# Reworked start of the hybrid attention layer: first modulation column by direct matmuls, PE fillers tied to arriving data, and a new order for the bias line and early weight work

A Trainium2 kernel in Tile, reviewed for correctness before it was run.

## The reference

~~~python
import math
import jax, jax.numpy as jnp
from jax import lax
import numpy as np
D_MODEL = 1024
BATCH = 1
SEQ = 512
DEPTH = 1
HEAD_DIM = 64
D_MIX = D_MODEL
A_HEADS = D_MIX // 2 // HEAD_DIM
A_KV = A_HEADS // 4
B_HEADS = D_MIX // 2 // HEAD_DIM
B_KV = B_HEADS // 4
D_A = A_HEADS * HEAD_DIM
D_B = B_HEADS * HEAD_DIM
KV_A = A_KV * HEAD_DIM
KV_B = B_KV * HEAD_DIM
N_HEADS_TOTAL = A_HEADS + B_HEADS
SWA_WINDOW = 128
ATTN_BLOCK = 128
CMP_LEN = 32
CMP_STRIDE = 16
CMP_HIDDEN = 256
SEL_LEN = 64
SEL_TOPK = 16
NSA_WINDOW = 512
NSA_Q_CHUNK = 32
N_NSA_BRANCHES = 3
N_BUCKETS = 32
MAX_DISTANCE = 128
FORCE_BONUS = 1e4
EPS = 1e-6
PROJ_SIZES = (D_A, KV_A, KV_A, D_A,
              D_B, KV_B, KV_B, KV_B, KV_B, KV_B, KV_B, D_B, B_HEADS * N_NSA_BRANCHES)
D_PROJ = sum(PROJ_SIZES)
kernel_name = "hybrid_swa_sink_nsa_adaln_block"
def _split_points():
    pts, acc = [], 0
    for s in PROJ_SIZES[:-1]:
        acc += s
        pts.append(acc)
    return pts
def rms_norm(x, gain):
    xf = x.astype(jnp.float32)
    y = xf * lax.rsqrt(jnp.mean(xf * xf, -1, keepdims=True) + EPS)
    return (y * gain.astype(jnp.float32)).astype(x.dtype)
def qk_norm(t, gain):
    tf = t.astype(jnp.float32)
    return tf * lax.rsqrt(jnp.mean(tf * tf, -1, keepdims=True) + EPS) * gain.astype(jnp.float32)
def t5_bucket(dist):
    n = jnp.maximum(dist, 0)
    max_exact = N_BUCKETS // 2
    nf = jnp.maximum(n, 1).astype(jnp.float32)
    large = max_exact + (jnp.log(nf / max_exact) / math.log(MAX_DISTANCE / max_exact)
                         * (N_BUCKETS - max_exact)).astype(jnp.int32)
    large = jnp.minimum(large, N_BUCKETS - 1)
    return jnp.where(n < max_exact, n, large)
def masked_softmax(logits, mask, sink=None):
    z = jnp.where(mask, logits, -jnp.inf)
    m = jnp.max(z, -1, keepdims=True)
    if sink is not None:
        m = jnp.maximum(m, sink)
    m = jnp.where(jnp.isfinite(m), m, 0.0)
    e = jnp.where(mask, jnp.exp(z - m), 0.0)
    denom = jnp.sum(e, -1, keepdims=True)
    if sink is not None:
        denom = denom + jnp.exp(sink - m)
    return e / jnp.maximum(denom, 1e-30)
def banded_gqa(q, k, v, window, head_bias, sinks):
    Bn, S, H, D = q.shape
    G = k.shape[2]
    R = H // G
    nblk = S // ATTN_BLOCK
    span = window + ATTN_BLOCK
    kp = jnp.pad(k.astype(jnp.float32), ((0, 0), (window, 0), (0, 0), (0, 0)))
    vp = jnp.pad(v.astype(jnp.float32), ((0, 0), (window, 0), (0, 0), (0, 0)))
    qb = q.reshape(Bn, nblk, ATTN_BLOCK, G, R, D).transpose(1, 0, 2, 3, 4, 5)
    hb = head_bias.astype(jnp.float32)
    sink = None if sinks is None else sinks.astype(jnp.float32).reshape(G, R, 1, 1)
    q_off = jnp.arange(ATTN_BLOCK)
    k_off = jnp.arange(span)
    def block(args):
        qi, i = args
        start = i * ATTN_BLOCK
        kb = lax.dynamic_slice_in_dim(kp, start, span, axis=1)
        vb = lax.dynamic_slice_in_dim(vp, start, span, axis=1)
        t = start + q_off
        s = start - window + k_off
        dist = t[:, None] - s[None, :]
        mask = (dist >= 0) & (dist < window) & (s[None, :] >= 0)
        bias = hb[t5_bucket(dist)].reshape(ATTN_BLOCK, span, G, R).transpose(2, 3, 0, 1)
        logits = jnp.einsum('btgrd,bsgd->bgrts', qi, kb) + bias
        p = masked_softmax(logits, mask, sink)
        return jnp.einsum('bgrts,bsgd->btgrd', p, vb)
    out = lax.map(block, (qb, jnp.arange(nblk)))
    return out.transpose(1, 0, 2, 3, 4, 5).reshape(Bn, S, H, D)
def compress_blocks(t, pos, w1, w2):
    Bn, S, G, D = t.shape
    nc = (S - CMP_LEN) // CMP_STRIDE + 1
    idx = jnp.arange(nc)[:, None] * CMP_STRIDE + jnp.arange(CMP_LEN)[None, :]
    blocks = t[:, idx] + pos[None, None, :, None, :]
    flat = blocks.transpose(0, 1, 3, 2, 4).reshape(Bn, nc, G, CMP_LEN * D)
    return jax.nn.silu(flat @ w1) @ w2
def nsa_cmp_sel(q, k_cmp, v_cmp, k_sel, v_sel, head_bias):
    Bn, S, H, D = q.shape
    G = k_sel.shape[2]
    R = H // G
    nc = k_cmp.shape[1]
    ns = S // SEL_LEN
    topk = min(SEL_TOPK, ns)
    qc_len = NSA_Q_CHUNK
    nch = S // qc_len
    kc = k_cmp.astype(jnp.float32)
    vc = v_cmp.astype(jnp.float32)
    ks_b = k_sel.astype(jnp.float32).reshape(Bn, ns, SEL_LEN, G, D).transpose(0, 3, 1, 2, 4)
    vs_b = v_sel.astype(jnp.float32).reshape(Bn, ns, SEL_LEN, G, D).transpose(0, 3, 1, 2, 4)
    c_lo = jnp.arange(nc) * CMP_STRIDE
    c_end = c_lo + CMP_LEN - 1
    s_lo = jnp.arange(ns) * SEL_LEN
    overlap = jnp.clip(jnp.minimum(c_lo[:, None] + CMP_LEN, s_lo[None, :] + SEL_LEN)
                       - jnp.maximum(c_lo[:, None], s_lo[None, :]), 0, None).astype(jnp.float32) / CMP_LEN
    tbl = head_bias.astype(jnp.float32).reshape(N_BUCKETS, G, R).transpose(1, 0, 2)
    g_idx = jnp.arange(G)[None, :, None, None]
    blk = jnp.arange(ns)
    gather = jax.vmap(jax.vmap(lambda kb, ix: kb[ix]))
    qch = q.reshape(Bn, nch, qc_len, G, R, D).transpose(1, 0, 2, 3, 4, 5)
    def chunk(args):
        qi, i = args
        t = i * qc_len + jnp.arange(qc_len)
        logits_c = jnp.einsum('btgrd,bngd->bgrtn', qi, kc)
        p_c = masked_softmax(logits_c, c_end[None, :] <= t[:, None])
        o_cmp = jnp.einsum('bgrtn,bngd->btgrd', p_c, vc)
        imp = jnp.einsum('bgrtn,nj->bgtj', p_c, overlap)
        cur = t // SEL_LEN
        valid = blk[None, :] <= cur[:, None]
        forced = (blk[None, :] == 0) | (blk[None, :] == cur[:, None]) | (blk[None, :] == cur[:, None] - 1)
        score = jnp.where(valid, imp + jnp.where(forced, FORCE_BONUS, 0.0), -jnp.inf)
        _, sel = lax.top_k(score, topk)
        kg = gather(ks_b, sel).reshape(Bn, G, qc_len, topk * SEL_LEN, D)
        vg = gather(vs_b, sel).reshape(Bn, G, qc_len, topk * SEL_LEN, D)
        spos = (sel[..., None] * SEL_LEN + jnp.arange(SEL_LEN)).reshape(Bn, G, qc_len, topk * SEL_LEN)
        dist = t[None, None, :, None] - spos
        bias = tbl[g_idx, t5_bucket(dist)].transpose(0, 1, 4, 2, 3)
        logits_s = jnp.einsum('btgrd,bgtld->bgrtl', qi, kg) + bias
        p_s = masked_softmax(logits_s, (dist >= 0)[:, :, None])
        o_sel = jnp.einsum('bgrtl,bgtld->btgrd', p_s, vg)
        return o_cmp, o_sel
    o_cmp, o_sel = lax.map(chunk, (qch, jnp.arange(nch)))
    o_cmp = o_cmp.transpose(1, 0, 2, 3, 4, 5).reshape(Bn, S, H, D)
    o_sel = o_sel.transpose(1, 0, 2, 3, 4, 5).reshape(Bn, S, H, D)
    return o_cmp, o_sel
def hybrid_layer(x, c, w_ada, b_ada, norm_gain, w_in, b_nsa_gate, q_gain_a, k_gain_a, sinks,
                 q_gain_b, k_gain_cmp, k_gain_sel, k_gain_win, cmp_pos_k, cmp_pos_v,
                 w_cmp_k1, w_cmp_k2, w_cmp_v1, w_cmp_v2, w_out, rel_bias):
    Bn, S, _ = x.shape
    qscale = HEAD_DIM ** -0.5
    mod = jax.nn.silu(c) @ w_ada + b_ada
    shift, scale, gate = jnp.split(mod, 3, axis=-1)
    h = rms_norm(x, norm_gain) * (1 + scale[:, None, :]) + shift[:, None, :]
    proj = h @ w_in
    (q_a, k_a, v_a, z_a, q_b, kc, vc, ks, vs, kw, vw, z_b, g_b) = jnp.split(proj, _split_points(), axis=-1)
    heads = lambda t, n: t.reshape(Bn, S, n, HEAD_DIM)
    qa = qk_norm(heads(q_a, A_HEADS), q_gain_a) * qscale
    ka = qk_norm(heads(k_a, A_KV), k_gain_a)
    o_a = banded_gqa(qa, ka, heads(v_a, A_KV), SWA_WINDOW, rel_bias[:, :A_HEADS], sinks)
    bias_b = rel_bias[:, A_HEADS:]
    qb = qk_norm(heads(q_b, B_HEADS), q_gain_b) * qscale
    k_cmp = qk_norm(compress_blocks(heads(kc, B_KV), cmp_pos_k, w_cmp_k1, w_cmp_k2), k_gain_cmp)
    v_cmp = compress_blocks(heads(vc, B_KV), cmp_pos_v, w_cmp_v1, w_cmp_v2)
    k_sel = qk_norm(heads(ks, B_KV), k_gain_sel)
    k_win = qk_norm(heads(kw, B_KV), k_gain_win)
    o_cmp, o_sel = nsa_cmp_sel(qb, k_cmp, v_cmp, k_sel, heads(vs, B_KV), bias_b)
    o_win = banded_gqa(qb, k_win, heads(vw, B_KV), NSA_WINDOW, bias_b, None)
    gb = jax.nn.sigmoid((g_b + b_nsa_gate).astype(jnp.float32)).reshape(Bn, S, B_HEADS, N_NSA_BRANCHES, 1)
    o_b = gb[..., 0, :] * o_cmp + gb[..., 1, :] * o_sel + gb[..., 2, :] * o_win
    y = jnp.concatenate([o_a.reshape(Bn, S, D_A) * jax.nn.silu(z_a.astype(jnp.float32)),
                         o_b.reshape(Bn, S, D_B) * jax.nn.silu(z_b.astype(jnp.float32))], axis=-1)
    out = y.astype(x.dtype) @ w_out
    return x + gate[:, None, :] * out
def setup_inputs(seed: int = 0) -> dict:
    key = jax.random.key(seed)
    ks = jax.random.split(key, 24)
    nrm = lambda k, shape, s: jax.random.normal(k, shape, jnp.float32) * s
    gain = lambda k, shape: 1.0 + 0.1 * jax.random.normal(k, shape, jnp.float32)
    L = DEPTH
    return {
        "x": nrm(ks[0], (BATCH, SEQ, D_MODEL), 1.0),
        "c": nrm(ks[1], (BATCH, D_MODEL), 1.0),
        "w_ada": nrm(ks[2], (L, D_MODEL, 3 * D_MODEL), 0.5 * D_MODEL ** -0.5),
        "b_ada": nrm(ks[3], (L, 3 * D_MODEL), 0.01),
        "norm_gain": gain(ks[4], (L, D_MODEL)),
        "w_in": nrm(ks[5], (L, D_MODEL, D_PROJ), D_MODEL ** -0.5),
        "b_nsa_gate": nrm(ks[6], (L, B_HEADS * N_NSA_BRANCHES), 0.1),
        "q_gain_a": gain(ks[7], (L, HEAD_DIM)),
        "k_gain_a": gain(ks[8], (L, HEAD_DIM)),
        "sinks": nrm(ks[9], (L, A_HEADS), 1.0),
        "q_gain_b": gain(ks[10], (L, HEAD_DIM)),
        "k_gain_cmp": gain(ks[11], (L, HEAD_DIM)),
        "k_gain_sel": gain(ks[12], (L, HEAD_DIM)),
        "k_gain_win": gain(ks[13], (L, HEAD_DIM)),
        "cmp_pos_k": nrm(ks[14], (L, CMP_LEN, HEAD_DIM), 0.5),
        "cmp_pos_v": nrm(ks[15], (L, CMP_LEN, HEAD_DIM), 0.5),
        "w_cmp_k1": nrm(ks[16], (L, CMP_LEN * HEAD_DIM, CMP_HIDDEN), (CMP_LEN * HEAD_DIM) ** -0.5),
        "w_cmp_k2": nrm(ks[17], (L, CMP_HIDDEN, HEAD_DIM), CMP_HIDDEN ** -0.5),
        "w_cmp_v1": nrm(ks[18], (L, CMP_LEN * HEAD_DIM, CMP_HIDDEN), (CMP_LEN * HEAD_DIM) ** -0.5),
        "w_cmp_v2": nrm(ks[19], (L, CMP_HIDDEN, HEAD_DIM), CMP_HIDDEN ** -0.5),
        "w_out": nrm(ks[20], (L, D_MIX, D_MODEL), D_MIX ** -0.5),
        "rel_bias": nrm(ks[21], (N_BUCKETS, N_HEADS_TOTAL), 0.5),
    }
def reference(x, c, w_ada, b_ada, norm_gain, w_in, b_nsa_gate, q_gain_a, k_gain_a, sinks,
              q_gain_b, k_gain_cmp, k_gain_sel, k_gain_win, cmp_pos_k, cmp_pos_v,
              w_cmp_k1, w_cmp_k2, w_cmp_v1, w_cmp_v2, w_out, rel_bias):
    for l in range(DEPTH):
        x = hybrid_layer(x, c, w_ada[l], b_ada[l], norm_gain[l], w_in[l], b_nsa_gate[l],
                         q_gain_a[l], k_gain_a[l], sinks[l], q_gain_b[l], k_gain_cmp[l],
                         k_gain_sel[l], k_gain_win[l], cmp_pos_k[l], cmp_pos_v[l],
                         w_cmp_k1[l], w_cmp_k2[l], w_cmp_v1[l], w_cmp_v2[l], w_out[l], rel_bias)
    return x
_drawn_inputs = setup_inputs
def setup_inputs(seed=0):
    import zlib
    import numpy as np
    out = dict(_drawn_inputs(seed))
    spreads = {}
    factors = {'b_ada': 8.0,
     'norm_gain': 5.675,
     'b_nsa_gate': 8.0,
     'q_gain_a': 8.0,
     'k_gain_a': 8.0,
     'sinks': 40.15,
     'q_gain_b': 8.0,
     'k_gain_cmp': 8.0,
     'k_gain_sel': 8.0,
     'k_gain_win': 8.0,
     'cmp_pos_k': 8.0,
     'cmp_pos_v': 2.705,
     'w_cmp_k1': 5.355,
     'w_cmp_k2': 5.53,
     'rel_bias': 3.987}
    for name, (base, spread) in spreads.items():
        noise = np.random.default_rng([zlib.crc32(name.encode()), seed]).standard_normal(out[name].shape)
        drawn = base * np.exp(spread * noise) if base else spread * noise
        out[name] = __import__('jax').numpy.asarray(drawn.astype(out[name].dtype))
    for name, factor in factors.items():
        out[name] = (out[name] * factor).astype(out[name].dtype)
    return out
~~~

## The kernel before

This version passed the check below.

Parts that the change does not touch are left out, as marked.

~~~python
from contextlib import ExitStack, contextmanager
import numpy as np
import concourse.bass as bass
import concourse.tile as tile
from concourse import mybir
from concourse._compat import with_exitstack
F32 = mybir.dt.float32
F32R = mybir.dt.float32r
I32 = mybir.dt.int32
BF16 = mybir.dt.bfloat16
AF = mybir.ActivationFunctionType
OP = mybir.AluOpType
AX = mybir.AxisListType
PSUM = bass.MemoryType.PSUM
DRAM = bass.MemoryType.DRAM
S, D, HD, NB = 512, 1024, 64, 4
EPS = 1e-6
BIG = 1e30
MAGIC, NEWTON = 0x5F1FFFF9, (0.703952253, 2.38924456)
BUCKET_STARTS = [0, 1, 2, 3, 4, 5, 6, 7, 8, 9, 10, 11, 12, 13, 14, 15, 16, 19, 21, 24, 27, 31, 35, 40,
                 46, 52, 59, 67, 77, 87, 99, 113]
LINE = 640
GW = 280
AHEAD = 6
NT2 = 40
WAIT_L, WAIT_M = 4, (0, 8)
PER_A, PER_B = 3.6, (3.5, 1.6, 7)
NEAR = 256
ND = (20, 2, 2, 3, 4)
NR = 4
LW = 4
PE_MODS = 2
def rev(ap):
    dims = [list(e) for e in ap.ap]
    step, n = dims[-1]
    dims[-1] = [-step, n]
    return bass.AP(tensor=ap.tensor, offset=ap.offset + step * (n - 1), ap=dims)
class Stream:
    def __init__(self, gen):
        self.gen, self.done, self.debt = gen, False, 0.0
    def adv(self, us):
        self.debt += us
        while not self.done and self.debt > 0:
            try:
                self.debt -= next(self.gen)
            except StopIteration:
                self.done = True
    def drain(self):
        self.adv(1e9)
@contextmanager
def in_order(tc, after=(), only=None):
# ... lines 52 to 56 left out
    for i in tc.nc.cur_bb.bb.instructions[n:]:
        if only and i.engine != only:
            continue
        if i.engine in last:
            tc.add_manual_dep(i, last[i.engine].name, info, reason="in_order")
        last[i.engine] = i
@with_exitstack
def hybrid_layer_kernel(ctx, tc, A, out):
    nc = tc.nc
    PE, DVE, ACT, POOL, SP = nc.tensor, nc.vector, nc.scalar, nc.gpsimd, nc.sync
    dram = ctx.enter_context(tc.tile_pool(name="dram", bufs=1, space=DRAM))
    con = ctx.enter_context(tc.tile_pool(name="con", bufs=1))
    t2 = ctx.enter_context(tc.tile_pool(name="t2", bufs=NT2))
    rawp = ctx.enter_context(tc.tile_pool(name="rawp", bufs=5))
    pw = ctx.enter_context(tc.tile_pool(name="pw", bufs=4))
    sm = ctx.enter_context(tc.tile_pool(name="sm", bufs=2))
    def T2(dt, name):
        return t2.tile([128, S], dt, name=name, tag="t2")
    def rsqrt(v, n):
        y = sm.tile([128, n], F32, name="n_y")
        t = sm.tile([128, n], F32, name="n_t")
        DVE.tensor_scalar(y.bitcast(I32), v.bitcast(I32), -0.5, float(MAGIC), op0=OP.mult, op1=OP.add)
        DVE.tensor_tensor(t, y, y, op=OP.mult)
        DVE.scalar_tensor_tensor(t, t, -0.375 * NEWTON[0], v, op0=OP.mult, op1=OP.mult)
        DVE.scalar_tensor_tensor(y, t, 0.375 * NEWTON[0] * NEWTON[1], y, op0=OP.add, op1=OP.mult)
        DVE.tensor_tensor(t, y, y, op=OP.mult)
        DVE.scalar_tensor_tensor(t, t, 64.0 / 9.0, v, op0=OP.mult, op1=OP.mult)
        DVE.scalar_tensor_tensor(t, t, -10.0 / 3.0, t, op0=OP.add, op1=OP.mult)
        DVE.scalar_tensor_tensor(y, t, 5.0, y, op0=OP.add, op1=OP.mult)
        return y
    first = con.tile([128, 168], F32, name="first")
    cT, prm, ident = first[:, 0:8], first[:, 8:40], first[:, 40:168]
    rest = con.tile([128, 960], F32, name="rest")
# ... lines 90 to 95 left out
    ones = con.tile([128, 1], F32, name="ones")
    DVE.memset(ones, 1.0)
    hh = [T2(F32R, f"hh{k}") for k in range(8)]
    hl = [T2(F32R, f"hl{k}") for k in range(8)]
    scrow = con.tile([128, D], F32, name="scrow")
    gate = con.tile([128, 8], F32, name="gate")
    line_d = dram.tile([2, 8, LINE], F32, name="line_d")
    kg = con.tile([128, 4, HD], F32, name="kg")
    nsink = con.tile([128, 8], F32, name="nsink")
    sc_col = con.tile([128, 8], F32, name="sc_col")
    prm1 = con.tile([128, 8], F32, name="prm1")
    prmg = con.tile([128, 16], F32, name="prmg")
    va = con.tile([128, NB, 128], F32, name="va")
    vs = con.tile([128, NB, 128], F32, name="vs")
    vw = con.tile([128, NB, 128], F32, name="vw")
    gsig = con.tile([128, NB, 24], F32, name="gsig")
    grev = con.tile([128, NB, 24], F32, name="grev")
# ... lines 113 to 117 left out
    def load_next():
        if pending:
            g, h = pending.pop(0)
            t = rawp.tile([128, 4, GW], F32, name="raw")
            if g[:4] == "gate":
                raws[g, h] = t.rearrange("p a b -> p (a b)")[:, 0:D]
            else:
                raws[g, h] = t[:, :, 0:A["w_" + g].shape[3]]
            SP.dma_start(raws[g, h], A["w_" + g][h])
    COL = ("kv_cmp", "z_a0", "z_a1", "z_b0", "z_b1", "o0", "o1", "o2", "o3")
    split_list = [(g, p) for g in ("kv_cmp", "kv_sel", "kv_win_g", "q_b0", "q_b1", "z_a0", "z_a1", "z_b0", "z_b1",
# ... lines 129 to 131 left out
    def split(g, p):
        if g in COL:
            src = raws[g, p % 2][:, :, 128 * (p // 2):128 * (p // 2) + 128]
        else:
            src = raws[g, p // 2][:, 2 * (p % 2):2 * (p % 2) + 2, :]
        sh = [src.shape[1], src.shape[2]]
        view = lambda t: t[:, 0:sh[0] * sh[1]].rearrange("p (k n) -> p k n", k=sh[0])
        wh = view(pw.tile([128, 2 * GW], F32R, name="wh"))
        wl = view(pw.tile([128, 2 * GW], F32R, name="wl"))
        ACT.activation(wh, src, AF.Copy)
        DVE.tensor_tensor(wl, src, wh.bitcast(F32), op=OP.subtract)
        pieces[g, p] = (wh, wl)
        if p == 3 or (p == (2 if g in COL else 1)):
            load_next()
    def split_to(g, p, ahead):
        while split_done[0] < min(len(split_list), split_pos[g, p] + ahead + 1):
            n, q = split_list[split_done[0]]
            if not all((n, h) in raws for h in ((0, 1) if n in COL else (q // 2,))):
                break
            split(n, q)
            split_done[0] += 1
    st = ExitStack()
    stp = st.enter_context(tc.tile_pool(name="stp", bufs=1))
    ps_pj = ctx.enter_context(tc.tile_pool(name="ps_pj", bufs=2, space=PSUM))
    spb = st.enter_context(tc.tile_pool(name="spb", bufs=1, space=PSUM))
    xTp = stp.tile([128, 8, S], F32, name="xTp")
    xT = [xTp[:, k] for k in range(8)]
    ada, wst = {}, {}
    ada_ring = stp.tile([128, NR, 2 * D], F32, name="ada_ring")
    wst_ring = stp.tile([128, NR, 768], F32, name="wst_ring")
    def load_ada(k):
        t = ada_ring[:, k % NR]
        if k < PE_MODS:
            ada[k] = t.rearrange("p (a b c) -> p a b c", a=8, b=2)
            for e in range(2):
                SP.dma_start(ada[k][:, 4 * e:4 * e + 4], A["w_ada_cols"][k][:, 4 * e:4 * e + 4])
        else:
            ada[k] = t.rearrange("p (a b) -> p a b", a=2)
            for e in range(2):
                SP.dma_start(ada[k][:, e], A["w_ada_rows"][k - PE_MODS][:, e])
    def load_wst(k):
        wst[k] = wst_ring[:, k % NR]
        SP.dma_start(wst[k], A["w_qkv_a"][k])
    scz = con.tile([128, 8, 32], F32, name="scz")
    macc = {}
    AB = con.tile([128, 8, 2], F32, name="AB")
    def mod_rows(k):
        for e, (factor, start) in enumerate(((0.5, prm[:, k:k + 1]), (prmg[:, 8 + k:9 + k], prmg[:, k:k + 1]))):
            DVE.tensor_tensor_reduce(out=ada[k][:, e], in0=ada[k][:, e], in1=scrow, scale=factor, scalar=start,
                                     op0=OP.mult, op1=OP.add, accum_out=AB[:, k, 1 - e:2 - e])
    def mod_pe(k):
        pm = ps_pj.tile([128, 512], F32, name="pj")[:, 0:256]
        for j in range(8):
            c = j % 4
            PE.matmul(pm[32 * c:32 * c + 32, :], scz[:, j, :], ada[k][:, j].rearrange("p a b -> p (a b)"),
                      start=j < 4, stop=j >= 4, skip_group_check=True)
        macc[k] = stp.tile([128, 2, 128], F32, name="macc0", bufs=2)
        ACT.activation(macc[k].rearrange("p a b -> p (a b)"), pm, AF.Copy)
    pj_q = [spb.tile([128, 512], F32, name=f"sq{tb}") for tb in range(4)]
    pj_kv = [spb.tile([128, 2, 256], F32, name=f"skv{p}") for p in range(2)]
    line_raw = rawp.tile([128, 4, GW], F32, name="raw").rearrange("p a b -> p (a b)")
    lsb = line_raw[:, 0:LINE]
    bl = line_raw[0:33, LINE:LINE + NEAR + 40]
    hf, y, ws = {}, {}, {}
    pcs = {}
    def mod_col(k):
        pc = pcs[k] = ps_pj.tile([128, 512], F32, name="pj")
        for s in range(2):
            PE.matmul(pc[:, s:s + 1], macc[k][:, s, :], ones, start=True, stop=True)
    def mod_ab(k):
        pc = pcs.pop(k)
        DVE.tensor_tensor(AB[:, k, 1:2], pc[:, 0:1], prm[:, k:k + 1], op=OP.add)
        DVE.scalar_tensor_tensor(AB[:, k, 0:1], pc[:, 1:2], prm1[:, k:k + 1], prm[:, 24 + k:25 + k],
                                 op0=OP.add, op1=OP.mult)
    def weights_high(k):
        ws[k] = (stp.tile([128, 768], F32R, name="swh", bufs=3), stp.tile([128, 768], F32R, name="swl", bufs=3))
        ACT.activation(ws[k][0], wst[k], AF.Copy)
    def weights_low(k):
        DVE.tensor_tensor(ws[k][1], wst[k], ws[k][0].bitcast(F32), op=OP.subtract)
    def scaled(k, by, parts=(slice(0, S),)):
        y[k] = xT[k]
        for c in parts:
            DVE.tensor_tensor(y[k][:, c], xT[k][:, c], by[:, c], op=OP.mult)
    def h_high(k, parts=(slice(0, S),)):
        hf[k] = T2(F32, "hf")
        for t in (hh[k], hf[k]):
            for c in parts:
                ACT.activation(t[:, c], y[k][:, c], AF.Identity, bias=AB[:, k, 1:2], scale=AB[:, k, 0:1])
    def h_low(k):
        DVE.tensor_tensor(hl[k], hf[k], hh[k].bitcast(F32), op=OP.subtract)
    def first_proj(k, n):
        h, w = ((hh[k], ws[k][0]), (hh[k], ws[k][1]), (hl[k], ws[k][0]))[n]
        f, l = k == 0 and n == 0, k == 7 and n == 2
        for tb in range(NB):
            lt = h[:, tb * 128:(tb + 1) * 128]
            PE.matmul(pj_q[tb], lt, w[:, 0:512], start=f, stop=l, skip_group_check=True)
            PE.matmul(pj_kv[tb // 2][:, tb % 2, :], lt, w[:, 512:768], start=f and tb % 2 == 0, stop=l,
                      skip_group_check=True)
    with in_order(tc) as begun:
        zero = con.tile([128, 512], BF16, name="zero")
        DVE.memset(zero, 0.0)
        DVE.memset(ada_ring[:, 0, 0:1], 0.0)
        DVE.memset(wst_ring[:, 0, 0:1], 0.0)
        POOL.memset(lsb[0:8, 0:LINE - NEAR], BIG)
        for k in range(8):
            SP.dma_start(xT[k], A["xT"][k])
        SP.dma_start(first, A["first"])
        SP.dma_start(bl, A["bias"])
        for k in range(NR):
            load_ada(k)
            load_wst(k)
            if k == 0:
                src = A["c"]
                SP.dma_start(scrow, bass.AP(tensor=src.tensor, offset=src.offset, ap=[[0, 128], [1, D]]))
        SP.dma_start(rest, A["rest"])
        DVE.memset(scz, 0.0)
        def dummies(n):
            for _ in range(n):
                PE.matmul(pj_kv[0].rearrange("p a b -> p (a b)"), zero[:, 0:128], zero, start=True, stop=True)
        dummies(ND[0])
        halves = [slice(0, 256), slice(256, 512)]
        pr = ps_pj.tile([128, 512], F32, name="pj")
        pl = pj_q[1][0:40, 0:NEAR]
        th = con.tile([128, 8], F32, name="th")
        for k in range(8):
            sq = stp.tile([128, S], F32, name="sacc") if k == 4 else T2(F32, "sq")
            if k % 4 == 0:
                sacc = sq
            for c in (halves if k == 7 else [slice(0, S)]):
                ACT.activation(sq[:, c], xT[k][:, c], AF.Square)
                if k % 4:
                    DVE.tensor_tensor(sacc[:, c], sacc[:, c], sq[:, c], op=OP.add)
            if k % 4 == 3:
                for tb in range(NB):
                    PE.matmul(pr[:, tb:tb + 1], sacc[:, tb * 128:(tb + 1) * 128], ones, start=k == 3 and tb == 0,
                              stop=k == 7 and tb == NB - 1, skip_group_check=True)
            if k == 3:
                dummies(ND[4])
        ACT.activation(th, cT, AF.Tanh, scale=0.5)
        DVE.scalar_tensor_tensor(sc_col, th, 1.0, cT, op0=OP.add, op1=OP.mult)
        DVE.tensor_scalar(scz[:, :, 0], sc_col, 0.5, None, op0=OP.mult)
        sx = con.tile([128, NB], F32, name="sx")
        DVE.tensor_scalar(sx, pr[:, 0:NB], 1.0 / D, EPS, op0=OP.mult, op1=OP.add)
        rx = rsqrt(sx, NB)
        DVE.tensor_scalar(prm1, prm[:, 8:16], 1.0, None, op0=OP.add)
        DVE.tensor_tensor(prmg[:, 0:8], prm1, prm[:, 24:32], op=OP.mult)
        DVE.tensor_scalar(prmg[:, 8:16], prm[:, 24:32], 0.5, None, op0=OP.mult)
        PE.matmul(pl, bl[:, NEAR:NEAR + 40], bl[:, 0:NEAR], start=True, stop=True)
        dummies(ND[1])
        ACT.copy(lsb[0:40, LINE - NEAR:LINE], pl)
        ACT.copy(lsb[32:40, 0:LINE - NEAR], lsb[32:40, LINE - NEAR:LINE - NEAR + 1].to_broadcast([8, LINE - NEAR]))
        for a in range(2):
            SP.dma_start(line_d[a], lsb[32 * a:32 * a + 8, :])
        mod_pe(0)
        rbp = ps_pj.tile([128, 512], F32, name="pj")
        for tb in range(NB):
            PE.transpose(rbp[:, tb * 128:(tb + 1) * 128], rx[:, tb:tb + 1].to_broadcast([128, 128]), ident)
        dummies(ND[2])
        mod_col(0)
        dummies(ND[3])
        weights_high(0)
        scaled(0, rbp, halves[:1])
        mod_ab(0)
        scaled(0, rbp, halves[1:])
        rb = stp.tile([128, S], F32, name="rb")
        hf[0] = T2(F32, "hf")
        for c in halves:
            ACT.activation(hh[0][:, c], y[0][:, c], AF.Identity, bias=AB[:, 0, 1:2], scale=AB[:, 0, 0:1])
        ACT.activation(rb, rbp, AF.Copy)
        ACT.activation(hf[0], y[0], AF.Identity, bias=AB[:, 0, 1:2], scale=AB[:, 0, 0:1])
        weights_low(0)
        scaled(1, rb)
        h_low(0)
        weights_high(1)
        weights_low(1)
        throw = T2(F32, "throw"), T2(F32, "throw")
        for e in range(2):
            ACT.activation(throw[e], scrow[:, 512 * e:512 * e + 512], AF.Tanh, scale=0.5)
        for e in range(2):
            v = scrow[:, 512 * e:512 * e + 512]
            DVE.scalar_tensor_tensor(v, throw[e], 1.0, v, op0=OP.add, op1=OP.mult)
        def new_tile(k):
            h_high(k, halves if k < 4 else (slice(0, S),))
            if k < 7:
                mod_rows(k + 1)
            h_low(k)
            if k < 7:
                scaled(k + 1, rb)
                weights_high(k + 1)
                weights_low(k + 1)
        for k in range(8):
            if k + NR < 8:
                load_ada(k + NR)
                load_wst(k + NR)
            elif k == LW:
                for _ in range(5):
                    load_next()
            for n in range(3):
                first_proj(k, n)
                if k == 0 and n == 0:
                    mod_pe(1)
                if k < 7 and n == 1:
                    if k == 0:
                        mod_col(1)
                        mod_ab(1)
                    new_tile(k + 1)
                if k >= 6 and n == 1:
                    split_to("kv_cmp", 2 * (k - 6) + 1, 0)
        DVE.tensor_tensor(kg[:, 0], qga, kga, op=OP.mult)
        DVE.tensor_tensor(kg[:, 1], qgb, kgs, op=OP.mult)
        DVE.tensor_tensor(kg[:, 2], qgb, kgw, op=OP.mult)
        DVE.tensor_tensor(kg[:, 3], qgb, kgc, op=OP.mult)
        DVE.tensor_scalar(kg[:, 0:3], kg[:, 0:3], -(HD ** -0.5), None, op0=OP.mult)
        DVE.tensor_scalar(kg[:, 3], kg[:, 3], HD ** -0.5, None, op0=OP.mult)
        DVE.tensor_scalar(nsink, sinks, -1.0, None, op0=OP.mult)
    mp = ctx.enter_context(tc.tile_pool(name="mp", bufs=1))
    def W2(name, shape=(128, 512)):
        return mp.tile(list(shape), F32, name=name, tag="w2", bufs=5)
    qraw = mp.tile([128, NB, 512], F32, name="qraw")
    qsq = [T2(F32, f"qsq{tb}") for tb in range(NB)]
    kraw = T2(F32, "kraw").rearrange("p (t n) -> p t n", t=NB)
    ksq = W2("ksq").rearrange("p (t n) -> p t n", t=NB)
    for tb in range(NB):
        ACT.activation(qsq[tb], pj_q[tb], AF.Square)
    for p in range(2):
        ACT.activation(ksq[:, 2 * p:2 * p + 2], pj_kv[p][:, :, 0:128], AF.Square)
    for p in range(2):
        ACT.activation(kraw[:, 2 * p:2 * p + 2], pj_kv[p][:, :, 0:128], AF.Copy)
    for tb in range(NB):
        ACT.activation(qraw[:, tb], pj_q[tb], AF.Copy)
    for p in range(2):
        ACT.activation(va[:, 2 * p:2 * p + 2, :], pj_kv[p][:, :, 128:256], AF.Copy)
    st.close()
    ps_px = ctx.enter_context(tc.tile_pool(name="ps_px", bufs=1, space=PSUM))
    ps_t = ctx.enter_context(tc.tile_pool(name="ps_t", bufs=2, space=PSUM))
    ps_s = ctx.enter_context(tc.tile_pool(name="ps_s", bufs=2, space=PSUM))
    ps_o = ctx.enter_context(tc.tile_pool(name="ps_o", bufs=1, space=PSUM))
    def PT():
        return ps_t.tile([128, 512], F32, name="pt")
    n_pj = [0]
    def PJ():
        n_pj[0] += 1
        return (ps_px if n_pj[0] % 3 == 0 else ps_pj).tile([128, 512], F32, name="pj")
    def unit_nat(g, tbs, n, bank):
        cost = 3 * max(n, 256) * 0.000425
        for t, tb in enumerate(tbs):
            for k in range(8):
                split_to(g, k // 2, AHEAD)
                wh, wl = pieces[g, k // 2]
                for m, (h, w) in enumerate(((hh[k], wh), (hh[k], wl), (hl[k], wh))):
                    PE.matmul(bank[:, t * n:(t + 1) * n], h[:, tb * 128:(tb + 1) * 128], w[:, k % 2, :],
                              start=k == 0 and m == 0, stop=k == 7 and m == 2)
                yield cost
    def unit_col(g, ch, bank, src=(hh, hl), tok=slice(0, S)):
        for k in range(8):
            split_to(g, 2 * ch + k // 4, AHEAD)
            wh, wl = (x[:, k % 4, :] for x in pieces[g, 2 * ch + k // 4])
            for m, (w, h) in enumerate(((wh, src[0][k]), (wh, src[1][k]), (wl, src[0][k]))):
                PE.matmul(bank, w, h[:, tok], start=k == 0 and m == 0, stop=k == 7 and m == 2)
            yield 0.65
    chain = {}
    @contextmanager
    def block():
        with in_order(tc, chain, PE.engine) as last:
            yield
        chain.update(last)
    HALF = (slice(0, 64), slice(64, 128))
# ... lines 399 to 401 left out
    for g in range(2):
        kT[0, g] = mp.tile([128, 2, S], F32R, name=f"kT0{g}")
        kTb[g] = mp.tile([128, 2, 2, S], F32R, name=f"kTb{g}")
        for br in range(2):
            kT[1 + br, g] = kTb[g][:, br]
    def sumsq(dst, src, nblk, on_act):
        sq = W2("sq")[:, 0:nblk * HD]
        if on_act:
            ACT.activation(sq.rearrange("p (a b) -> p a b", a=src.shape[1]) if len(src.shape) == 3 else sq,
                           src, AF.Square)
        else:
            POOL.tensor_tensor(sq, src, src, op=OP.mult)
        DVE.tensor_reduce(dst, sq.rearrange("p (b d) -> p b d", d=HD), AX.X, OP.add)
    def rnorm(ssq, n):
        DVE.tensor_scalar(ssq, ssq, 1.0 / HD, EPS, op0=OP.mult, op1=OP.add)
        return rsqrt(ssq, n)
    def q_scale(src, rn, heads):
        qn = W2("qn", (128, 8, HD))
        DVE.tensor_tensor(qn.rearrange("p (t h) d -> p t h d", t=NB), src,
                          rn[:, :, :, None].to_broadcast([128, NB, 2, HD]), op=OP.mult)
        yield 0.0
        pt = PT()
        for tb in range(NB):
            PE.transpose(pt[:, tb * 128:(tb + 1) * 128], qn[:, 2 * tb:2 * tb + 2].rearrange("p a d -> p (a d)"), ident)
        blocks = lambda ap: ap.rearrange("p (t q) -> p t q", t=NB)
        for n, h in enumerate(heads):
# ... lines 428 to 432 left out
    def k_scale(ty, src, rn):
        kn = W2("kn", (128, 8, HD))
        DVE.tensor_tensor(kn, src.rearrange("p t (g d) -> p (t g) d", d=HD), rn[:, :, None].to_broadcast([128, 8, HD]),
                          op=OP.mult)
        DVE.tensor_tensor(kn, kn, kg[:, ty:ty + 1, :].to_broadcast([128, 8, HD]), op=OP.mult)
        yield 0.0
        pt = PT()
        for t in range(NB):
            PE.transpose(pt[:, t * 128:(t + 1) * 128], kn[:, 2 * t:2 * t + 2].rearrange("p g d -> p (g d)"), ident)
        for g in range(2):
            part, k = pt[HALF[g], :], kT[ty, g]
# ... lines 444 to 449 left out
    def prep_a():
        ss = sm.tile([128, 40], F32, name="ss_a")
        for tb in range(NB):
            DVE.tensor_reduce(ss[:, 8 * tb:8 * tb + 8], qsq[tb].rearrange("p (b d) -> p b d", d=HD), AX.X, OP.add)
        DVE.tensor_reduce(ss[:, 32:40], ksq.rearrange("p t (g d) -> p (t g) d", d=HD), AX.X, OP.add)
        rn = rn_a[0] = rnorm(ss, 40)
        yield 0.0
# ... lines 457 to 463 left out
    def cmp_x(kv, bank):
        tt = T2(F32, "cmpt").rearrange("p (g n i) -> p g n i", g=2, i=8)
        for g in range(2):
            for par in range(2):
                src = bank[64 * g:64 * g + 64, par:512:2].rearrange("p (n i) -> p n i", i=8)
                dst = tt[64 * par:64 * par + 64, g]
                if g:
                    DVE.tensor_copy(dst, src)
                else:
                    ACT.activation(dst, src, AF.Copy)
        x = mp.tile([128, 2, 2, 32, 8], F32, name="pp", bufs=3)
        with in_order(tc, begun):
            DVE.memset(x[:, 1, :, 31:32], 0.0)
        for half, n in ((0, 32), (1, 31)):
            DVE.tensor_tensor(x[:, half, :, 0:n], tt[:, :, 32 - n:32],
                              pos[:, kv, None, None, 8 * half:8 * half + 8].to_broadcast([128, 2, n, 8]), op=OP.add)
        X[kv] = x
    def cmp_mlp():
        ph = ps_s.tile([128, 512], F32, name="s")
        for half in range(2):
            for _ in range(WAIT_M[half]):
                yield 0.0
            with block():
                for ii in range(8 * half, 8 * half + 8):
                    for kv in range(2):
                        PE.matmul(ph[64 * kv:64 * kv + 64, 0:256], X[kv][:, half, :, :, ii % 8].rearrange("p g n -> p (g n)"),
                                  raws[f"cmp{kv}", ii // 4][:, ii % 4, :], start=ii == 0, stop=ii == 15,
                                  skip_group_check=True)
                    if ii % 4 == 3:
                        load_next()
                        load_next()
            yield 3.6
        th_ = W2("cth", (128, 256))
        ACT.activation(th_, ph[:, 0:256], AF.Tanh, scale=0.5)
        sh = W2("csh", (128, 256))
        DVE.scalar_tensor_tensor(sh, th_, 1.0, ph[:, 0:256], op0=OP.add, op1=OP.mult)
        yield 0.0
        pt = PT()
        for hc in range(2):
            PE.transpose(pt[:, 128 * hc:128 * hc + 128], sh[:, 128 * hc:128 * hc + 128], ident)
        sT = W2("csT", (128, 2, 64))
        sTv = W2("csTv", (128, 2, 2, 4, 32))
        ptv = pt[:, 0:256].rearrange("p (c n) -> p c n", c=2)
        ACT.activation(sT, ptv[:, :, 0:64], AF.Copy, scale=0.5)
        for hc in range(2):
            DVE.tensor_scalar(sTv[:, hc], ptv[:, hc, 64:128].rearrange("p (g n) -> p g n", g=2)[:, :, None, :]
                              .to_broadcast([128, 2, 4, 32]), 0.5, None, op0=OP.mult)
        yield 0.25
        po = ps_s.tile([128, 512], F32, name="s")
        for hc in range(2):
            PE.matmul(po[0:64, 0:64], sT[:, hc, :], w2[:, 0, hc, :], start=hc == 0, stop=hc == 1)
        pv = ps_s.tile([128, 512], F32, name="s")
        for g in range(2):
            for hc in range(2):
                PE.matmul(pv[:, 64 * g:64 * g + 64], sTv[:, hc, g].rearrange("p r n -> p (r n)"), w2[:, 1, hc, :],
                          start=hc == 0, stop=hc == 1)
        for g in range(2):
            vc[g] = mp.tile([128, HD], F32, name=f"vc{g}")
            ACT.activation(vc[g], pv[:, 64 * g:64 * g + 64], AF.Copy)
        kcn = mp.tile([64, 2, HD], F32, name="kcn")
        sq = mp.tile([64, HD], F32, name="kcsq")
        ssk = sm.tile([128, 1], F32, name="ssk")
        DVE.memset(ssk, 1.0)
        ACT.activation(sq, po[0:64, 0:64], AF.Square, accum_out=ssk[0:64, :])
        rn = rnorm(ssk, 1)
        DVE.scalar_tensor_tensor(kcn, po[0:64, None, 0:64].to_broadcast([64, 2, HD]), rn[0:64, :],
                                 kg[0:64, 3:4, :].to_broadcast([64, 2, HD]), op0=OP.mult, op1=OP.mult)
        yield 1.3
        pt = PT()
        PE.transpose(pt[:, 0:64], kcn.rearrange("p a d -> p (a d)"), ident[0:64, 0:64])
        kTc = mp.tile([128, 2, 32], F32, name="kTc")
        DVE.tensor_copy(kTc.rearrange("p g n -> p (g n)"), pt[:, 0:64])
        yield 0.1
        X["kTc"] = kTc
    def cmp_attn():
        kTc = X["kTc"]
        L = [mp.tile([128, 2, 257], F32, name="pa", bufs=3).rearrange("p a b -> p (a b)")[:, 0:512]
             .rearrange("p (a b c) -> p a b c", a=2, b=2) for _ in range(2)]
        pss = [ps_s.tile([128, 512], F32, name="s"), PJ()]
        with block():
            for g in range(2):
                for r in range(4):
                    PE.matmul(pss[g][32 * r:32 * r + 32, :], kTc[:, g, :], qs[8 + 4 * g + r].bitcast(F32),
                              start=True, stop=True)
        for g in range(2):
            ps = pss[g]
# ... lines 550 to 553 left out
            for i in range(NB):
                PE.transpose(pt[:, 128 * i:128 * i + 128], st_[:, 128 * i:128 * i + 128], ident)
            for i in range(NB):
                DVE.tensor_tensor(L[i // 2][:, i % 2, g].rearrange("p (r n) -> p r n", r=4),
                                  pt[:, 128 * i:128 * i + 128].rearrange("p (r n) -> p r n", r=4),
                                  cmask[:, i:i + 1, :].to_broadcast([128, 4, 32]), op=OP.add)
            yield 0.44
        for e in range(2):
            Lv = L[e].rearrange("p i g (r n) -> p (i g r) n", n=32)
            m = sm.tile([128, 16], F32, name="cm")
            DVE.tensor_reduce(m, Lv, AX.X, OP.max)
            DVE.tensor_scalar(m, m, -1e25, None, op0=OP.max)
            DVE.tensor_tensor(Lv, Lv, m[:, :, None].to_broadcast([128, 16, 32]), op=OP.subtract)
            ACT.activation(Lv, Lv, AF.Exp)
            dn = sm.tile([128, 16], F32, name="cd")
            DVE.tensor_reduce(dn, Lv, AX.X, OP.add)
            DVE.tensor_scalar(dn, dn, 1e-30, None, op0=OP.max)
            DVE.reciprocal(dn, dn)
            DVE.tensor_tensor(dn.rearrange("p (i h) -> p i h", i=2), dn.rearrange("p (i h) -> p i h", i=2),
                              gsig[:, 2 * e:2 * e + 2].rearrange("p i (h c) -> p i h c", c=3)[:, :, :, 0], op=OP.mult)
            DVE.tensor_tensor(Lv, Lv, dn[:, :, None].to_broadcast([128, 16, 32]), op=OP.mult)
            yield 0.0
        for _ in range(WAIT_L):
            yield 0.0
        for g in range(2):
            pt = PT()
            for i in range(NB):
                PE.transpose(pt[:, 128 * i:128 * i + 128], L[i // 2][:, i % 2, g, :], ident)
            PTc[g] = T2(F32, f"ptc{g}")
            ACT.activation(PTc[g], pt, AF.Copy)
            yield 0.44
    def gate_slice(q):
        for h in range(2):
            n, w = 2 * q + h, raws[f"gate{q}", h]
            DVE.tensor_tensor_reduce(out=w, in0=w, in1=scrow, scale=0.5, scalar=prm[:, 16 + n:17 + n],
                                     op0=OP.mult, op1=OP.add, accum_out=gate[:, n:n + 1])
            load_next()
            yield 0.0
    posts = []
    def with_posts(gen):
        for cost in gen:
            if posts:
                c = next(posts[0], None)
                if c is None:
                    posts.pop(0)
                else:
                    cost += c
            yield cost
# ... lines 602 to 604 left out
    def post_k(ty, kr):
        ss = sm.tile([128, 8], F32, name="ss_k")
        sumsq(ss, kr.rearrange("p t n -> p (t n)"), 8, True)
        rn = rnorm(ss, 8)
        yield from k_scale(ty, kr, rn)
    def post_gate():
        gs = gsig.rearrange("p a b -> p (a b)")
        ACT.activation(gs, gs, AF.Tanh, scale=0.5)
        DVE.tensor_scalar(gs, gs, 0.5, 0.5, op0=OP.mult, op1=OP.add)
        pt = PT()
        PE.matmul(pt[:, 0:96], anti, gs, start=True, stop=True)
        DVE.tensor_copy(grev.rearrange("p a b -> p (a b)"), pt[:, 0:96])
        yield 0.2
    def post_q(qr, half):
        ss = sm.tile([128, 16], F32, name="ss_q")
        for p in range(2):
            sumsq(ss[:, 8 * p:8 * p + 8], qr[:, 2 * p:2 * p + 2].rearrange("p t n -> p (t n)"), 8, True)
        yield 0.0
        rn = rnorm(ss, 16).rearrange("p (t h) -> p t h", t=NB)
# ... lines 624 to 627 left out
    def gen1():
# ... lines 629 to 641 left out
        kr = W2("kr", (128, NB, 128))
        for tb in range(NB):
            b = PJ()
            yield from with_posts(unit_nat("kv_win_g", (tb,), GW, b))
            ACT.activation(vw[:, tb, :], b[:, 128:256], AF.Copy)
            DVE.tensor_tensor(gsig[:, tb, :], b[:, 256:280], bnsa, op=OP.add)
            ACT.activation(kr[:, tb, :], b[:, 0:128], AF.Copy)
        posts.insert(0, post_k(2, kr))
        posts.insert(0, post_gate())
        for half in range(2):
            qr = mp.tile([128, NB, 256], F32, name="pp", bufs=3)
# ... lines 653 to 659 left out
    def post_z(n, b):
        t = W2("zth")
        ACT.activation(t, b, AF.Tanh, scale=0.5)
        z = W2("sza") if n < 4 else T2(F32, "szb")
        DVE.scalar_tensor_tensor(z, t, 1.0, b, op0=OP.add, op1=OP.mult)
        yield 0.0
        if n < 4:
            make_y(n, o_a[n], z)
        else:
            sz[n - 4] = z
    yh, yl = {}, {}
# ... lines 671 to 676 left out
    def gen2():
# ... lines 678 to 684 left out
        yield from flush_posts()
    bias = {}
    def load_bias_a(r):
        t = mp.tile([128, 2, 256], F32, name="bias", bufs=4)
        for g in range(2):
            src = line_d[0, 4 * g + r:4 * g + r + 1, :]
            SP.dma_start(t[:, g, :], bass.AP(tensor=src.tensor, offset=src.offset + 256, ap=[[1, 128], [1, 256]]))
        bias["a", r] = t
    def load_bias_b(r):
        for g in range(2):
            t = mp.tile([128, 512], F32, name="bias", bufs=4)
            src = line_d[1, 4 * g + r:4 * g + r + 1, :]
            SP.dma_start(t, bass.AP(tensor=src.tensor, offset=src.offset, ap=[[1, 128], [1, 512]]))
            bias["b", r, g] = t
    def slot_scores_both(sl, P):
        r = sl["id"][1]
        nm = sm.tile([128, 2, 2], F32, name="nm2", bufs=2)
        dn = sm.tile([128, 2, 2], F32, name="dn2", bufs=2)
        for g in range(2):
            ps = ps_s.tile([128, 512], F32, name="s")[:, 0:256].rearrange("p (b k) -> p b k", b=2)
# ... lines 705 to 714 left out
    def slot_scores(sl):
# ... lines 716 to 718 left out
        P = mp.tile([128, 2, 257], F32, name="pa", bufs=3) if kind == "a" else mp.tile([128, 2, 512], F32, name="pp", bufs=3)
# ... lines 720 to 722 left out
        nm = sm.tile([128, 2], F32, name="nm", bufs=4)
        dn = sm.tile([128, 2], F32, name="dn", bufs=4)
        ps_a = ps_s.tile([128, 512], F32, name="s") if kind == "a" else None
        for g in range(2):
            h = (0 if kind == "a" else 8) + 4 * g + r
            ps = ps_a[:, 256 * g:256 * g + w] if kind == "a" else ps_s.tile([128, 512], F32, name="s")[:, 0:w]
# ... lines 729 to 745 left out
    def slot_scale(sl):
# ... lines 747 to 749 left out
        if br == 3:
            rr = sm.tile([128, 2, 2], F32, name="rr2", bufs=2)
# ... lines 752 to 757 left out
        rr = sm.tile([128, 2], F32, name="rr", bufs=4)
# ... lines 759 to 767 left out
    def slot_trans(sl):
# ... lines 769 to 771 left out
        if nb <= 2:
            T = T2(F32, "ptT").rearrange("p (g b q) -> p g b q", g=2, b=2)
# ... lines 774 to 779 left out
        else:
            sl["T"] = []
            for g in range(2):
                T = T2(F32, "ptT").rearrange("p (b q) -> p b q", b=4)
# ... lines 784 to 789 left out
    def slot_pv(sl):
        kind, r, br, i = sl["id"]
        if (kind, r) not in po:
            po[kind, r] = ps_o.tile([128, 512], F32, name="po")
# ... lines 794 to 867 left out
    with in_order(tc, late, ACT.engine):
        xrs = []
        for n in range(2):
            xrs.append(mp.tile([128, S], F32, name="xr", tag="qc", bufs=2))
            ACT.dma_start(xrs[n], A["xT"][n])
    for n in range(8):
        if n < 2:
            xr = xrs[n]
        else:
            xr = mp.tile([128, S], F32, name="xr", tag="qc", bufs=2)
# ... lines 878 to 938 left out
def kernel(**inputs):
# ... lines 940 to 943 left out
    for name, arr in _layout(inputs).items():
        arrays[f"in_{name}"] = arr
        aps[name] = nc.dram_tensor(f"in_{name}", arr.shape, mybir.dt.from_np(arr.dtype), kind="ExternalInput").ap()
    out = nc.dram_tensor("out_dram", (8, 128, S), F32, kind="ExternalOutput").ap()
# ... lines 948 to 952 left out
~~~

## The change

The change shortens the path to the first projection. The first shift/scale column is now accumulated straight into PSUM by `mod_direct`, with the `w_ada` blocks as stationary operand and `sc_half` as a one-column moving operand, in place of the `mod_pe`, copy and `mod_col` chain. The PE is kept busy by `fillers`, some of which take `xT` or the squared tiles as moving operand, so that they issue when that data arrives rather than in one burst. The bias line, the tile-1 weight split and the `scrow` SiLU move off the critical path, and the first `w_ada` block is loaded in four pieces.

~~~diff
--- before.py
+++ after.py
@@ -25,9 +25,9 @@
 NT2 = 40
 WAIT_L, WAIT_M = 4, (0, 8)
 PER_A, PER_B = 3.6, (3.5, 1.6, 7)
 NEAR = 256
-ND = (20, 2, 2, 3, 4)
+ND = 14
 NR = 4
 LW = 4
 PE_MODS = 2
 def rev(ap):
@@ -162,10 +162,11 @@
     def load_ada(k):
         t = ada_ring[:, k % NR]
         if k < PE_MODS:
             ada[k] = t.rearrange("p (a b c) -> p a b c", a=8, b=2)
-            for e in range(2):
-                SP.dma_start(ada[k][:, 4 * e:4 * e + 4], A["w_ada_cols"][k][:, 4 * e:4 * e + 4])
+            n = 2 if k == 0 else 4
+            for e in range(0, 8, n):
+                SP.dma_start(ada[k][:, e:e + n], A["w_ada_cols"][k][:, e:e + n])
         else:
             ada[k] = t.rearrange("p (a b) -> p a b", a=2)
             for e in range(2):
                 SP.dma_start(ada[k][:, e], A["w_ada_rows"][k - PE_MODS][:, e])
@@ -197,8 +198,13 @@
     def mod_col(k):
         pc = pcs[k] = ps_pj.tile([128, 512], F32, name="pj")
         for s in range(2):
             PE.matmul(pc[:, s:s + 1], macc[k][:, s, :], ones, start=True, stop=True)
+    def mod_direct(k, js):
+        for j in js:
+            for s in range(2):
+                PE.matmul(pcs[k][:, s:s + 1], ada[k][:, j, s, :], sc_half[:, j:j + 1], start=j == 0 and s == 0,
+                          stop=j == 7 and s == 1, skip_group_check=True)
     def mod_ab(k):
         pc = pcs.pop(k)
         DVE.tensor_tensor(AB[:, k, 1:2], pc[:, 0:1], prm[:, k:k + 1], op=OP.add)
         DVE.scalar_tensor_tensor(AB[:, k, 0:1], pc[:, 1:2], prm1[:, k:k + 1], prm[:, 24 + k:25 + k],
@@ -235,82 +241,87 @@
         POOL.memset(lsb[0:8, 0:LINE - NEAR], BIG)
         for k in range(8):
             SP.dma_start(xT[k], A["xT"][k])
         SP.dma_start(first, A["first"])
-        SP.dma_start(bl, A["bias"])
         for k in range(NR):
             load_ada(k)
+            if k == 0:
+                SP.dma_start(bl, A["bias"])
             load_wst(k)
-            if k == 0:
+            if k == 1:
                 src = A["c"]
                 SP.dma_start(scrow, bass.AP(tensor=src.tensor, offset=src.offset, ap=[[0, 128], [1, D]]))
         SP.dma_start(rest, A["rest"])
         DVE.memset(scz, 0.0)
-        def dummies(n):
+        def fillers(n, over=None):
             for _ in range(n):
-                PE.matmul(pj_kv[0].rearrange("p a b -> p (a b)"), zero[:, 0:128], zero, start=True, stop=True)
-        dummies(ND[0])
+                rhs = zero if over is None else over.bitcast(BF16)[:, 0:512]
+                PE.matmul(pj_kv[0].rearrange("p a b -> p (a b)"), zero[:, 0:128], rhs, start=True, stop=True)
+        fillers(ND)
         halves = [slice(0, 256), slice(256, 512)]
         pr = ps_pj.tile([128, 512], F32, name="pj")
-        pl = pj_q[1][0:40, 0:NEAR]
+        pl = pj_q[3][0:40, 0:NEAR]
         th = con.tile([128, 8], F32, name="th")
+        sc_half = con.tile([128, 8], F32, name="sc_half")
+        def sums(acc, f, l):
+            for tb in range(NB):
+                PE.matmul(pr[:, tb:tb + 1], acc[:, tb * 128:(tb + 1) * 128], ones, start=f and tb == 0,
+                          stop=l and tb == NB - 1, skip_group_check=True)
         for k in range(8):
             sq = stp.tile([128, S], F32, name="sacc") if k == 4 else T2(F32, "sq")
             if k % 4 == 0:
                 sacc = sq
             for c in (halves if k == 7 else [slice(0, S)]):
                 ACT.activation(sq[:, c], xT[k][:, c], AF.Square)
                 if k % 4:
                     DVE.tensor_tensor(sacc[:, c], sacc[:, c], sq[:, c], op=OP.add)
-            if k % 4 == 3:
-                for tb in range(NB):
-                    PE.matmul(pr[:, tb:tb + 1], sacc[:, tb * 128:(tb + 1) * 128], ones, start=k == 3 and tb == 0,
-                              stop=k == 7 and tb == NB - 1, skip_group_check=True)
+                if k == 7:
+                    fillers(2, sq[:, c])
             if k == 3:
-                dummies(ND[4])
+                sums(sacc, True, False)
+            if k in (5, 6):
+                fillers(2, xT[k])
+            if k == 6:
+                fillers(1, xT[7])
+        sums(sacc, False, True)
         ACT.activation(th, cT, AF.Tanh, scale=0.5)
         DVE.scalar_tensor_tensor(sc_col, th, 1.0, cT, op0=OP.add, op1=OP.mult)
-        DVE.tensor_scalar(scz[:, :, 0], sc_col, 0.5, None, op0=OP.mult)
+        DVE.tensor_scalar(sc_half, sc_col, 0.5, None, op0=OP.mult)
         sx = con.tile([128, NB], F32, name="sx")
         DVE.tensor_scalar(sx, pr[:, 0:NB], 1.0 / D, EPS, op0=OP.mult, op1=OP.add)
         rx = rsqrt(sx, NB)
         DVE.tensor_scalar(prm1, prm[:, 8:16], 1.0, None, op0=OP.add)
         DVE.tensor_tensor(prmg[:, 0:8], prm1, prm[:, 24:32], op=OP.mult)
         DVE.tensor_scalar(prmg[:, 8:16], prm[:, 24:32], 0.5, None, op0=OP.mult)
-        PE.matmul(pl, bl[:, NEAR:NEAR + 40], bl[:, 0:NEAR], start=True, stop=True)
-        dummies(ND[1])
-        ACT.copy(lsb[0:40, LINE - NEAR:LINE], pl)
-        ACT.copy(lsb[32:40, 0:LINE - NEAR], lsb[32:40, LINE - NEAR:LINE - NEAR + 1].to_broadcast([8, LINE - NEAR]))
-        for a in range(2):
-            SP.dma_start(line_d[a], lsb[32 * a:32 * a + 8, :])
-        mod_pe(0)
+        DVE.tensor_copy(scz[:, :, 0], sc_half)
+        pcs[0] = ps_pj.tile([128, 512], F32, name="pj")
+        fillers(2)
+        for q in range(3):
+            mod_direct(0, (2 * q, 2 * q + 1))
+            fillers(1)
         rbp = ps_pj.tile([128, 512], F32, name="pj")
+        mod_direct(0, (6, 7))
         for tb in range(NB):
             PE.transpose(rbp[:, tb * 128:(tb + 1) * 128], rx[:, tb:tb + 1].to_broadcast([128, 128]), ident)
-        dummies(ND[2])
-        mod_col(0)
-        dummies(ND[3])
+        PE.matmul(pl, bl[:, NEAR:NEAR + 40], bl[:, 0:NEAR], start=True, stop=True)
+        fillers(2)
         weights_high(0)
-        scaled(0, rbp, halves[:1])
         mod_ab(0)
-        scaled(0, rbp, halves[1:])
+        scaled(0, rbp, halves)
         rb = stp.tile([128, S], F32, name="rb")
         hf[0] = T2(F32, "hf")
         for c in halves:
             ACT.activation(hh[0][:, c], y[0][:, c], AF.Identity, bias=AB[:, 0, 1:2], scale=AB[:, 0, 0:1])
+        ACT.copy(lsb[0:40, LINE - NEAR:LINE], pl)
         ACT.activation(rb, rbp, AF.Copy)
         ACT.activation(hf[0], y[0], AF.Identity, bias=AB[:, 0, 1:2], scale=AB[:, 0, 0:1])
         weights_low(0)
         scaled(1, rb)
         h_low(0)
-        weights_high(1)
-        weights_low(1)
+        ACT.copy(lsb[32:40, 0:LINE - NEAR], lsb[32:40, LINE - NEAR:LINE - NEAR + 1].to_broadcast([8, LINE - NEAR]))
+        for a in range(2):
+            SP.dma_start(line_d[a], lsb[32 * a:32 * a + 8, :])
         throw = T2(F32, "throw"), T2(F32, "throw")
-        for e in range(2):
-            ACT.activation(throw[e], scrow[:, 512 * e:512 * e + 512], AF.Tanh, scale=0.5)
-        for e in range(2):
-            v = scrow[:, 512 * e:512 * e + 512]
-            DVE.scalar_tensor_tensor(v, throw[e], 1.0, v, op0=OP.add, op1=OP.mult)
         def new_tile(k):
             h_high(k, halves if k < 4 else (slice(0, S),))
             if k < 7:
                 mod_rows(k + 1)
@@ -329,12 +340,19 @@
             for n in range(3):
                 first_proj(k, n)
                 if k == 0 and n == 0:
                     mod_pe(1)
+                    weights_high(1)
+                    for e in range(2):
+                        ACT.activation(throw[e], scrow[:, 512 * e:512 * e + 512], AF.Tanh, scale=0.5)
                 if k < 7 and n == 1:
                     if k == 0:
                         mod_col(1)
                         mod_ab(1)
+                        weights_low(1)
+                        for e in range(2):
+                            v = scrow[:, 512 * e:512 * e + 512]
+                            DVE.scalar_tensor_tensor(v, throw[e], 1.0, v, op0=OP.add, op1=OP.mult)
                     new_tile(k + 1)
                 if k >= 6 and n == 1:
                     split_to("kv_cmp", 2 * (k - 6) + 1, 0)
         DVE.tensor_tensor(kg[:, 0], qga, kga, op=OP.mult)
~~~

## The check

The check is the build for the chip, then a run in the instruction-level simulator with its race detector on. The run must end, and the outputs must be finite and agree with the reference within bounds. The ways it can end:

A. it passes
B. a data race: two accesses to the same memory (SBUF, PSUM or DRAM) that nothing orders, a PSUM bank conflict among them
C. a semaphore race: a wait that different increments can meet, or an increment or clear that is not ordered with a wait and can change what the wait sees
D. deadlock or hang: instructions wait on each other for ever, whether the build finds the cycle, the simulator stops, or the run times out
E. NaN or inf turns up in an output or on the way
F. wrong values: finite, but they differ from the reference by more than the check allows
G. a read of memory that was never written or still holds another tile's data, or an access out of bounds
H. the build refuses the kernel: no space, an operand or instruction that the hardware rules do not allow, or a check of the builder such as low-precision accumulation
I. the chip stops the program with an error

## The review, before the run

**`pj` slots (two banks).** First writes come in the order `pr`, `pcs[0]`, `rbp`, `pm` of `mod_pe(1)`, `pc` of `mod_col(1)`.
- `rbp` waits for the `sx` read of `pr`.
- `pm` waits for `mod_ab(0)`.
- `pc` waits for `scaled(0, rbp, halves)` and the `rb` copy.

Each of these readers is emitted before the PE instruction that waits for it, and `in_order` keeps that order per engine. No cycle.

**`mod_direct`.** The only start is `j == 0 and s == 0`. The Trainium skill's PSUM page says a starting matmul clears the written-bits of the whole bank on the 32-partition quadrants it writes, here all four. Column 1 therefore overwrites at j=0, and both columns then add over j=1..7. Fillers in between go to another bank. The sum over p and j of `ada[p,j,s,m]*sc_half[p,j]` equals what `mod_pe` plus `mod_col` gave. Safe.

**DMA pieces.** For k=0, n=2 gives e=0,2,4,6. For k=1, n=4 gives e=0,4. All eight blocks are covered. `load_ada(4)` reuses ring entry 0 after `mod_direct(0)`, an ordinary tracked dependency.

**`pl` in `pj_q[3]`.** The PE writes it, `ACT.copy(lsb[0:40, ...], pl)` reads it, and `first_proj(0, 0)` overwrites it later. This is tracked, and the ACT copy needs nothing from `first_proj`. The line stores still follow both copies.

**`scrow`, `scz`, `ws[1]`.** The SiLU on `scrow` precedes `new_tile(1)`, whose `mod_rows(2)` is its first user. `scz[:, :, 0]` is written before `mod_pe(1)`. `weights_low(1)` precedes `first_proj(1, 1)`. The t2 first-write order (`hf[0]`, the two `throw` tiles, `hf[1]`) is unchanged.

**Space.** `sc_half` adds 32 bytes per partition. The pools `con`, `t2`, `rawp`, `pw`, `sm` and `stp`, counted by their `bufs`, come to roughly 229 kB. The version before was within 32 bytes of the same total, so a small build risk remains.

**Fillers: the place that deserves the least trust.** The old `dummies` multiplied zeros by zeros. The new code has `rhs = zero if over is None else over.bitcast(BF16)[:, 0:512]`, called with `xT[5]`, `xT[6]`, `xT[7]` and both halves of the last `sq`.

The bitcast does not convert. It cuts each fp32 word into two bf16 patterns. The high half is an ordinary number. The low half is the bottom 16 mantissa bits, which are effectively random for normal draws and their squares. A bf16 whose eight exponent bits are all ones is Inf or NaN, which happens for about one low half in 256.

One call reads 256 × 128 = 32,768 low halves, so about 128 are non-finite. Zero weights do not mask them, because 0 × Inf and 0 × NaN are NaN. A low-half column has at least one bad partition with probability 1 − (255/256)^128 ≈ 0.39. About 100 of the 512 columns of `pj_kv[0]` therefore become NaN on every partition. The first such filler is at k=5.

The final output would survive. The last `fillers(2)` writes zeros with start=True, `first_proj` starts the bank again, and nothing reads `pj_kv[0]` in between. A check on final outputs alone would pass. A simulator that checks instruction operands or results for finiteness stops at the first `fillers(2, xT[k])`. No line keeps the low halves finite, so this suspicion stays open.

The bitcast also changes element size, from 256 to 512 columns or 512 to 1024. Every other bitcast shown keeps the size, so a refusal by the builder is a smaller risk.

**Ordering of filler reads.** `scaled` later overwrites `xT[5..7]` in place. The PE reads come earlier and are tracked as write-after-read.

Chances: A 28, B 2, C 1, D 3, E 54, F 2, G 3, H 6, I 1.

Forecast: E

## The result

The version produced NaN or inf.

~~~text
NonfiniteError: xTp_114 has 121 nan elements, 0.18463134765625%
~~~

## The repair

A later version passed the same check. Against the failing version:

~~~diff
--- before.py
+++ after.py
@@ -248,20 +248,20 @@
                 SP.dma_start(bl, A["bias"])
             load_wst(k)
             if k == 1:
                 src = A["c"]
                 SP.dma_start(scrow, bass.AP(tensor=src.tensor, offset=src.offset, ap=[[0, 128], [1, D]]))
         SP.dma_start(rest, A["rest"])
         DVE.memset(scz, 0.0)
         def fillers(n, over=None):
             for _ in range(n):
-                rhs = zero if over is None else over.bitcast(BF16)[:, 0:512]
-                PE.matmul(pj_kv[0].rearrange("p a b -> p (a b)"), zero[:, 0:128], rhs, start=True, stop=True)
+                l, m = (zero[:, 0:128], zero) if over is None else (over[:, 0:128], over[:, 128:256])
+                PE.matmul(pj_kv[0].rearrange("p a b -> p (a b)")[:, 0:m.shape[1]], l, m, start=True, stop=True)
         fillers(ND)
         halves = [slice(0, 256), slice(256, 512)]
         pr = ps_pj.tile([128, 512], F32, name="pj")
         pl = pj_q[3][0:40, 0:NEAR]
         th = con.tile([128, 8], F32, name="th")
         sc_half = con.tile([128, 8], F32, name="sc_half")
         def sums(acc, f, l):
             for tb in range(NB):
                 PE.matmul(pr[:, tb:tb + 1], acc[:, tb * 128:(tb + 1) * 128], ones, start=f and tb == 0,
~~~

## Why

**The fault.** The cause is this line in `fillers`:

`rhs = zero if over is None else over.bitcast(BF16)[:, 0:512]`

Together with the call `fillers(2, xT[k])`, it feeds reinterpreted input data to the PE. `xT` holds fp32 values. The bitcast converts nothing; it presents each 4-byte word as two 2-byte bf16 patterns. One half carries the sign, the exponent and the top mantissa bits, and is an ordinary finite number. The other half is the low 16 mantissa bits, which were never meant to be read as a number.

**The arithmetic.** A bf16 with all eight exponent bits set is Inf or NaN. Of 65,536 patterns, 256 are of that kind; two of them are Inf and 254 are NaN. The view has 128 × 512 = 65,536 elements, of which 32,768 are low halves. If these bits are uniform, 32,768 × 254 / 65,536 = 127 NaNs are expected.

The tool reports "121 nan elements, 0.18463134765625%", and 121 / 65,536 is exactly 0.18463134765625%. The denominator fits the bf16 view. An fp32 slice `xT[k]` also has 128 × 512 elements, but it holds finite loaded inputs, which the version that passed reads as fp32 without complaint, and 121 is close to the 127 expected of the view. The whole fp32 tile `xTp` has 128 × 8 × 512 = 524,288 elements, which would give about 0.023%. The tensor named is `xTp_114`, so the objection is to the operand of the filler and not to the PSUM result in `pj_kv[0]`.

**Which call.** Three calls read `xT`: those for `k in (5, 6)` and `fillers(1, xT[7])`. They sit inside `in_order`, and in code order the call at k=5 is first. The message names only the whole tile, so k=5 follows from that order and is not printed.

**The zero weights do not help.** The stationary operand `zero[:, 0:128]` was meant to make the product harmless, but 0 × NaN is NaN. A check on operands fires before that matters.

**The repair.** It replaces the line by

`l, m = (zero[:, 0:128], zero) if over is None else (over[:, 0:128], over[:, 128:256])`

Both operands are now read as the fp32 numbers they are, so moderate finite inputs give finite products. The old view of 512 bf16 elements covered 256 fp32 columns, and the new slices cover the same 256 columns. The filler therefore still waits for the same data.

The second changed line passes `l` and `m` and, with `[:, 0:m.shape[1]]`, fits the output to 128 columns when `over` is given. For plain fillers `m.shape[1]` is 512, as before.

This cures the fault, since the fillers no longer read a pattern under a dtype it was not written in. The repair touches nothing else; `mod_direct`, the DMA pieces, `pl` in `pj_q[3]` and the `scrow` order stand in the version that passed.

**Not settled.** The fillers on `sq[:, c]` read squared values through the same bitcast and would very likely have tripped the same check; this was not run. The exact count of 121 depends on the drawn `x`.

## On a chip

The outputs would most likely be unharmed. NaN would reach `pj_kv[0]`, but the plain zero fillers and then `first_proj` start that bank again before anything reads it, and the Trainium skill's PSUM page says a starting matmul overwrites the data; this rests on that page and the code, and was not run on a chip.

## The review in hindsight

The review chose E and was right. The deciding step was to ask what the bitcast does to the bits: "The low half is the bottom 16 mantissa bits, which are effectively random". It then counted 32,768 low halves and predicted about 128 non-finite values. The tool found 121 NaNs in the same 65,536-element view.

It also separated two questions that are easily merged. The final output would survive, because the bank is started again, yet a check on operands or results would stop earlier, at `fillers(2, xT[k])`. That split is why A kept 28: the review could not tell from the code where finiteness is checked, though the list of outcomes under The check says "in an output or on the way". The message, which names `xTp`, answers that it includes what an instruction reads.

The doubts about SBUF space and about the size-changing bitcast are closed by the run, since the kernel was built and reached execution. The review has no real flaw on the fault itself.

## What to carry to other kernels

When fp32 data is bitcast to bf16, half of the resulting values are raw mantissa bits, and where those bits are effectively random about one in 256 of them is Inf or NaN. Check every such view even where the result is thrown away, since the simulator objected here to an operand of a dummy matmul. A zero operand does not neutralise NaN. To tie a filler to arriving data, read that data in its own dtype, as the version that passed does.
